# A change to a kernel

A Trainium2 kernel in Tile. Each change is traced through the code before it is run; then its result is given, and at the end why.

## The inputs

From the reference program:

~~~python
D_MODEL = 1024
BATCH = 1
SEQ = 256
DEPTH = 2
FOURIER_WIDTH = D_MODEL // 2
FOURIER_GROUPS = 4
CONV_WIDTH = D_MODEL // 2
CONV_KERNEL = 31
HEAD_DIM = 64
N_Q_HEADS = D_MODEL // HEAD_DIM
N_KV_HEADS = N_Q_HEADS // 4
WINDOW = 128
BLOCK = 128
ROPE_THETA = 10000.0
N_EXPERTS = 16
EXPERT_FF = D_MODEL
CAPACITY_FACTOR = 2
EPS = 1e-6
N_EVEN = (DEPTH + 1) // 2
N_ODD = DEPTH // 2
F32 = jnp.float32
DEPTH_2 = 1
GRID_W = 64
CTX_LEN = 256
N_MIX_GROUPS = 4
D_GROUP = D_MODEL // N_MIX_GROUPS
D_MIX = N_MIX_GROUPS * D_GROUP
A_HEADS = 4
A_QK = 32
A_V = D_GROUP // A_HEADS
Q_BLOCK = 128
ROPE_BASE = 10000.0
B_HEADS = 4
B_DIM = D_GROUP // B_HEADS
WIN_R = 8
WIN_C = 16
POOL_SIZES = (2, 4, 8, 16)
POOL_CH = D_GROUP // len(POOL_SIZES)
HY_CH = D_GROUP
HY_ORDER = 2
HY_SHORT = 3
HY_BANDS = 16
HY_EMB = 1 + 2 * HY_BANDS
HY_HIDDEN = 64
HY_SIN_FREQ = 1.0
HY_MIN_DECAY = math.log(1e-2) / 1.5
HY_MAX_DECAY = math.log(1e-2) / 0.3
N_EXPERT_GROUPS = 4
TOPK_GROUPS = 1
TOP_K = 2
def setup_inputs(seed=0):
    out = dict(first_inputs(seed))
    for name, value in second_inputs(seed + 1).items():
        if name != "x":
            out[name + "_2"] = value
    return out
def setup_inputs(seed=0):
    import zlib
    import numpy as np
    out = dict(_drawn_inputs(seed))
    spreads = {}
    factors = {'mix_norm_g': 8.0,
     'ffn_norm_g': 3.786,
     'conv_b': 3.47,
     'conv_ln_g': 8.0,
     'conv_ln_b': 8.0,
     'attn_sink': 8.0,
     'router_b': 8.0,
     'b_rpb_2': 34.04,
     'a_lambda_2': 3.678,
     'pool_scale_2': 2.865}
    for name, (base, spread) in spreads.items():
        noise = np.random.default_rng([zlib.crc32(name.encode()), seed]).standard_normal(out[name].shape)
        drawn = base * np.exp(spread * noise) if base else spread * noise
        out[name] = jnp.asarray(drawn.astype(out[name].dtype))
    for name, factor in factors.items():
        out[name] = (out[name] * factor).astype(out[name].dtype)
    return out
~~~

## The kernel

This version passes the check below. Parts that the changes do not touch are left out, as marked.

~~~python
import math
from contextlib import ExitStack, contextmanager
import numpy as np
import concourse.bass as bass
import concourse.tile as tile
from concourse import mybir
from concourse._compat import with_exitstack
F32 = mybir.dt.float32
BF16 = mybir.dt.bfloat16
I32 = mybir.dt.int32
U32 = mybir.dt.uint32
AF = mybir.ActivationFunctionType
OP = mybir.AluOpType
AX = mybir.AxisListType
PSUM = bass.MemoryType.PSUM
D = 1024
S = 256
E = 16
# ... lines 19 to 30 left out
        self.at, self.n, self.parts = {}, 0, []
# ... lines 32 to 36 left out
        self.at[name] = (self.n, w)
# ... lines 38 to 51 left out
    p.add("iota_r", np.tile(np.arange(256), (128, 1)))
# ... lines 53 to 214 left out
    for nm, w in (("fc_w_out", i["fc_w_out"][0]), ("attn_w_out", wo), ("w_out_2", i["w_out_2"][0])):
# ... lines 216 to 228 left out
        self.tiles = tiles
    def __getitem__(self, at):
        return self.tiles[at[1] // 2][(at[0], at[1] % 2) + tuple(at[2:])]
class Stream:
    def __init__(self, nc, pool, order):
        self.nc, self.pool, self.order = nc, pool, order
        self.tiles, self.freed = {}, set()
        self.issued = 0
    def pump(self):
        while self.issued < len(self.order):
# ... lines 239 to 243 left out
            for i, (key, shape) in enumerate(zip(keys, shapes)):
                v = t[:, i * SLOT:i * SLOT + int(np.prod(shape))]
                self.tiles[key] = v.rearrange("p (a b) -> p a b", a=shape[0]) if len(shape) == 2 else v
# ... lines 247 to 250 left out
    def get(self, key):
        self.pump()
        while key not in self.tiles:
            self.starved()
        return self.tiles[key]
# ... lines 256 to 258 left out
def weave(*gens):
    live = [list(g) if isinstance(g, tuple) else [g, 1] for g in gens]
    while live:
        for g in list(live):
            for _ in range(g[1]):
                try:
                    next(g[0])
# ... lines 266 to 268 left out
def run(g):
    for _ in g:
        pass
@with_exitstack
def trunk_kernel(ctx: ExitStack, tc: tile.TileContext, I: dict, O: dict):
    nc = tc.nc
    V, A, G, T = nc.vector, nc.scalar, nc.gpsimd, nc.tensor
    keep = ctx.enter_context(tc.tile_pool(name="keep", bufs=1, reuse_waits="tile"))
# ... lines 277 to 280 left out
    small = ctx.enter_context(tc.tile_pool(name="small", bufs=2))
# ... lines 282 to 287 left out
    vec = keep.tile([128, I["vec"].shape[1]], F32, name="vec")
    nc.sync.dma_start(vec, I["vec"])
    x = keep.tile([128, 2, D], F32, name="x")
# ... lines 291 to 295 left out
    def cv(name, p0=0, p1=128):
        o, w = MC.at[name]
        return cst[p0:p1, o:o + w]
# ... lines 299 to 301 left out
    ident = cv("ident")
    order = []
    def put(ap, *keys):
        if len(keys) == 1:
            order.append((keys, [ap.shape[1:]], ap))
        else:
            order.append((keys, [ap.shape[2:]] * 2, ap.rearrange("p i a b -> p (i a b)")))
# ... lines 309 to 319 left out
    def by_cols(key, cs):
        for c in cs:
            put(I[key][CHUNKS[key].index(c)], ((key, c), 0), ((key, c), 1))
    def rows_at(key, per):
        return lambda kt: st.get((key, kt // per))[:, kt % per]
    def free(key, n):
        st.done(*[(key, i) for i in range(n)])
    def experts(l, lo=0, hi=E):
# ... lines 328 to 362 left out
    for e in range(E):
        for nm in ("w1", "w3", "w2"):
# ... lines 365 to 368 left out
    for i, nm in enumerate(("c", "c2", "cx")):
        A.activation(cond[:, i], vv(nm), AF.Silu)
    both = keep.tile([128, 8, 2, 16], F32, name="cond_both")
    V.tensor_copy(both, cond[:, 1:3].rearrange("p e k -> p k e")[:, :, :, None].to_broadcast([128, 8, 2, 16]))
    ada, gqs = {}, {}
    queue_behind = []
    def ada_steps(key, cnd, bias, lo, ctx_too=False, wide=False, on_v=""):
        nm = f"{key[0]}{key[1]}"
# ... lines 377 to 381 left out
        def add_rows_(kt, w, into):
            c = cond[:, 1 if key[0] == 2 else 0, kt:kt + 1]
            for h in range(0, w.shape[-1], 1024):
# ... lines 385 to 389 left out
        def over_partitions(src, m):
            acc, n = bank(), src.shape[-1] // (128 // m)
            for q in range(128 // m):
                T.matmul(acc[m * q:m * q + m, :n], cv("ones")[:, :m], src[:, q * n:(q + 1) * n], start=True, stop=True)
            return acc
        acc = None if "s" in on_v else bank()
        for kt in range(8):
            while not st.ready((key, "ss", kt)):
                yield True
            w = st.get((key, "ss", kt))
            if acc is None:
# ... lines 401 to 410 left out
        if acc is None:
            acc = over_partitions(w0, 32)
            st.done((key, "ss", 0))
        row = small.tile([128, 512], F32, name="adrow", bufs=1)
# ... lines 415 to 436 left out
        for i in range(4):
            while not st.ready((key, "g", i)):
                yield True
            w = st.get((key, "g", i))
            for k in range(2):
                kt = 2 * i + k
                if acc is None:
# ... lines 444 to 448 left out
            if i or acc is not None:
# ... lines 450 to 452 left out
        if acc is None:
# ... lines 454 to 457 left out
    def ada_first(l, h):
        return ada_steps((l, h), lambda kt, m: cond[:, 0, kt:kt + 1].to_broadcast([128, m]), I["ada_b"][l, h], 0,
                         on_v=ON_V[l, h])
    def ada_second(h):
        if h == 0:
            cnd = lambda kt, m: both[:, kt].rearrange("p e r -> p (e r)")
        else:
            cnd = lambda kt, m: cond[:, 1, kt:kt + 1].to_broadcast([128, m])
# ... lines 466 to 468 left out
    def part(g, n):
        for _ in range(n):
            next(g)
            yield
    def fill(n=1):
        while n and fillers:
            try:
                if next(fillers[0]):
                    return True
                n -= 1
            except StopIteration:
                fillers.pop(0)
# ... lines 481 to 490 left out
    def sums(ss, b, h, src):
        junk = bank()
        A.activation(junk, src[:, b, h * 512:(h + 1) * 512], AF.Square, accum_out=ss[:, b, h:h + 1])
    def all_sums(src):
        ss = small.tile([128, 2, 2], F32, name="ss")
        for b in range(2):
            for h in range(2):
                sums(ss, b, h, src)
# ... lines 499 to 501 left out
        A.activation(spare, after, AF.Sqrt, scale=0.0)
    def inv_root(m, n=2):
        r = small.tile([128, 8], F32, name="root")[:, :n]
        t = small.tile([128, 8], F32, name="step", bufs=1)[:, :n]
# ... lines 506 to 508 left out
        V.tensor_tensor(t, t, m, op=OP.mult)
        V.scalar_tensor_tensor(r, t, 1.5, r, op0=OP.add, op1=OP.mult)
        return r
    def rstd(ss):
        r = small.tile([128, 2], F32, name="r")
        V.tensor_tensor(r, ss[:, :, 0], ss[:, :, 1], op=OP.add)
        V.tensor_scalar(r, r, 1.0 / D, EPS, op0=OP.mult, op1=OP.add)
        return inv_root(r)
    def scale_rows(n, src, r):
        V.tensor_scalar(n[:, 0], src[:, 0], r[:, 0:1], None, op0=OP.mult)
        A.activation(n[:, 1], src[:, 1], AF.Copy, scale=r[:, 1:2])
# ... lines 520 to 529 left out
    def modulate(hT, ps4, shsc):
        for d2, p in enumerate(ps4):
# ... lines 532 to 548 left out
    def gate_rows(gb, gq):
        for h in range(2):
            p = bank()
            for q in range(2):
                r = 32 * (2 * h + q)
                T.matmul(p[:, q * 256:(q + 1) * 256], ident[:, r:r + 1].to_broadcast([128, 128]), gq, start=True, stop=True)
# ... lines 555 to 560 left out
    def add_gated(acc, gb, b, h, pool, ss, tag, bufs=2):
        hs = slice(h * 512, (h + 1) * 512)
        t = pool.tile([128, 512], F32, name=tag, bufs=bufs)
        V.tensor_tensor(t, acc, gb[h], op=OP.mult)
        V.tensor_tensor(x[:, b, hs], x[:, b, hs], t, op=OP.add)
        sums(ss, b, h, x)
    def filters(spec):
        L, L2 = filter_consts(), I["fw_pack"]
        fl, fw = st.get(("fl", 0))[:, 0], st.get(("fw", 0))[:, 0]
# ... lines 570 to 574 left out
        with tc.tile_pool(name="filt", bufs=1, reuse_waits="tile") as wk:
            w3 = fc_("w3", 65)
            h = fc_("zT", 33)
            for k, w in enumerate((fc_("w1", 33), fc_("w2", 64))):
# ... lines 579 to 591 left out
            for b in range(2):
                for o in range(2):
                    p = bank()
                    T.matmul(p, h[:, b * 128:(b + 1) * 128], w3[:, o * 512:(o + 1) * 512], start=True, stop=True)
                    V.tensor_tensor(hf[:, b, o], p.rearrange("p (e c) -> p e c", e=2),
                                    dec[:, b][:, None, :].to_broadcast([128, 2, 256]), op=OP.mult)
            yield
            rn = wk.tile([128, 2, 256], F32, name="rn")
            for o in range(2):
                p = bank()
                for b in range(2):
                    sq = sd[:, o, b]
                    A.activation(sq, hf[:, b, o].rearrange("p e c -> p (e c)"), AF.Square)
                    T.matmul(p, cv("ones"), sq, start=b == 0, stop=b == 1)
# ... lines 606 to 613 left out
            for b in range(2):
                for j, op in enumerate((OP.add, OP.subtract)):
# ... lines 616 to 628 left out
    def reduce_angle(r, ang, shape, pool):
        k = pool.tile(shape, F32, name="turns", bufs=1)
        V.tensor_scalar(k, ang, 1.0 / (2 * math.pi), MAGIC, op0=OP.mult, op1=OP.add)
        V.tensor_scalar(k, k, -MAGIC, None, op0=OP.add)
        src = ang
        for c in TWO_PI:
            V.scalar_tensor_tensor(r, k, -c, src, op0=OP.mult, op1=OP.add)
            src = r
        V.tensor_scalar(r, r, PI_IN, -PI_IN, op0=OP.min, op1=OP.max)
    def mixer0():
        L0 = l0_consts()
        with tc.tile_pool(name="m0", bufs=1, reuse_waits="tile") as wk, ExitStack() as inner:
# ... lines 641 to 643 left out
            mixT = wk.tile([128, 8, S], F32, name="mixT")
# ... lines 645 to 648 left out
            tp = st.get(("tp", 0))
# ... lines 650 to 652 left out
            for dst, nm, j in ((kc[:, 0], "tc", 0), (kc[:, 1], "tc", 1), (ks[:, 0], "ts", 0), (ks[:, 1], "ts", 1), (kb, "tb0", 0)):
# ... lines 654 to 658 left out
            for _ in range(8):
                next(a00)
# ... lines 661 to 674 left out
            with tc.tile_pool(name="m0a", bufs=1, reuse_waits="tile") as wa:
                hT = wa.tile([128, 8, S], F32, name="hT")
# ... lines 677 to 686 left out
                dft = st.get(("dft", 0))
# ... lines 688 to 696 left out
            wb = inner.enter_context(tc.tile_pool(name="m0b", bufs=1, reuse_waits="tile"))
            Y = [wb.tile([128, 512], F32, name=f"Y{f}") for f in range(4)]
            for j in range(2):
                re, im = U[j], U[2 + j]
                t = wb.tile([128, 512], F32, name="yt", bufs=2)
                V.tensor_tensor(Y[j], re, kc[:, j], op=OP.mult)
                V.tensor_tensor(t, im, ks[:, j], op=OP.mult)
                V.tensor_tensor(Y[j], Y[j], t, op=OP.subtract)
                t = wb.tile([128, 512], F32, name="yt", bufs=2)
                V.tensor_tensor(Y[2 + j], im, kb if j == 0 else kc[:, 1], op=OP.mult)
                V.tensor_tensor(t, re, ks[:, j], op=OP.mult)
                V.tensor_tensor(Y[2 + j], Y[2 + j], t, op=OP.add)
            c0 = st.get(("c0", 0))
# ... lines 710 to 723 left out
            st6 = small.tile([128, 2, 6], F32, name="st6")
            mv = small.tile([128, 2, 2], F32, name="mv")
            rs = small.tile([128, 2], F32, name="rs")
            z = ug
            pc = []
            for b in range(2):
                p = bank()
                T.matmul(p, cv("ones", 0, 1), cb, start=True, stop=False)
                for f in (0, 2, 1, 3):
                    T.matmul(p, inv[:, f, b * 128:(b + 1) * 128], Y[f], start=False, stop=f == 3)
# ... lines 734 to 736 left out
            V.tensor_scalar(rs, mv[:, :, 1], EPS, None, op0=OP.add)
            rs = inv_root(rs)
            for b in range(2):
                V.tensor_scalar(z[:, b], pc[b], mv[:, b, 0:1], rs[:, b:b + 1], op0=OP.subtract, op1=OP.mult)
# ... lines 741 to 767 left out
            gb = gate_rows([wb.tile([128, 512], F32, name=f"Y{h}") for h in range(2)], gqs[0, 0])
            ss = small.tile([128, 2, 2], F32, name="ss")
# ... lines 770 to 776 left out
    def router_setup(key, rw, rb, pool):
# ... lines 778 to 780 left out
        V.tensor_tensor(w[:, :, :16], vv(rw).rearrange("p (k e) -> p k e", k=8), shsc[:, 1][:, :, None].to_broadcast([128, 8, 16]), op=OP.mult)
        p = bank()
        for kt in range(8):
            T.matmul(p[:, :16], shsc[:, 0, kt:kt + 1].to_broadcast([128, 128]), vv(rw)[:, kt * 16:kt * 16 + 16],
                     start=kt == 0, stop=kt == 7)
        bias = pool.tile([128, 16], F32, name="rbias")
        if rb is None:
# ... lines 788 to 791 left out
    def router(nT, w, bias, lg, r):
# ... lines 793 to 797 left out
        parts = small.tile([128, S], F32, name="parts", bufs=1)
        for b, copy in enumerate((V.tensor_copy, A.copy)):
            copy(parts[:, b * 128:(b + 1) * 128], p[:, b * 128:(b + 1) * 128])
        p = bank()
        for b in range(2):
            T.matmul(p[:, b * 16:b * 16 + 16], parts[:, b * 128:(b + 1) * 128], cv("sum4"), start=True, stop=True)
        for b in range(2):
            V.scalar_tensor_tensor(lg[:, b], p[:, b * 16:b * 16 + 16], r[:, b:b + 1], bias, op0=OP.mult, op1=OP.add)
        mx = small.tile([128, 2], F32, name="mx")
        V.tensor_reduce(mx, lg, axis=AX.X, op=OP.max, negate=True)
        den = small.tile([128, 2], F32, name="den")
# ... lines 809 to 811 left out
        V.tensor_tensor(lg, lg, den[:, :, None].to_broadcast([128, 2, 16]), op=OP.mult)
    def moe_ec(l, ss, side=None, last=None):
        shsc, gq = ada[l, 1], gqs[l, 1]
        with tc.tile_pool(name=f"moe{l}", bufs=1, reuse_waits="tile") as wk:
            n = wk.tile([128, 2, D], F32, name="n")
            oh = wk.tile([128, 2, 512], F32, name="oh")
            cc = wk.tile([128, 20], F32, name="cc")
            xgs = {}
            def gather(g):
                xg = xgs[g] = wk.tile([128, 8, 128], F32, name="xg", bufs=2)
                for d4 in range(2):
                    p = bank()
                    for j in range(4):
                        dt = 4 * d4 + j
                        for b in range(2):
                            T.matmul(p[:, j * 128:(j + 1) * 128], n[:, b, dt * 128:(dt + 1) * 128],
                                     oh[:, b, g * 128:(g + 1) * 128], start=b == 0, stop=b == 1)
                    for j in range(4):
                        dt = 4 * d4 + j
                        if j % 2:
                            A.activation(xg[:, dt], p[:, j * 128:(j + 1) * 128], AF.Identity,
                                         bias=shsc[:, 0, dt:dt + 1], scale=shsc[:, 1, dt:dt + 1])
                        else:
                            V.tensor_scalar(xg[:, dt], p[:, j * 128:(j + 1) * 128], shsc[:, 1, dt:dt + 1],
                                            shsc[:, 0, dt:dt + 1], op0=OP.mult, op1=OP.add)
            nT = [wk.tile([128, 8, 128], F32, name="xg", bufs=2) for _ in range(2)]
# ... lines 838 to 848 left out
            afs = [wk.tile([16, S], F32, name="hid", bufs=2) for _ in range(2)]
# ... lines 850 to 861 left out
            bd = wk.tile([128, D], F32, name="Y")[:16, :512].rearrange("p (a b) -> p a b", a=16)
            pi = bank()
            for e0, e1 in ((0, 4), (4, 16)):
                V.tensor_tensor(bd[:, e0:e1], idx[:, None, :].to_broadcast([16, e1 - e0, 32]),
                                ident[:16, e0:e1, None].to_broadcast([16, e1 - e0, 32]), op=OP.mult)
                T.matmul(pi[:, 32 * e0:32 * e1], cv("ones", 0, 16), bd[:, e0:e1].rearrange("p a b -> p (a b)"), start=True, stop=True)
                for b in range(2):
                    V.tensor_scalar(oh[:, b, 32 * e0:32 * e1], pi[:, 32 * e0:32 * e1], cv("iota_c")[:, b:b + 1], None, op0=OP.is_equal)
# ... lines 870 to 872 left out
            V.tensor_copy(rep[:, 0], vals[:, None, :].to_broadcast([16, 4, 32]))
            V.tensor_tensor(rep[:, 1], idx[:, None, :].to_broadcast([16, 4, 32]),
                            cv("m4", 0, 16).rearrange("p (a b) -> p a b", a=4), op=OP.mult)
            p = bank()
            T.matmul(p[:, 0:16], rep[:, 0].rearrange("p a b -> p (a b)"), ident[:16, :16], start=True, stop=True)
            T.matmul(p[:, 16:20], rep[:, 1].rearrange("p a b -> p (a b)"), cv("g4", 0, 16), start=True, stop=True)
            V.tensor_copy(cc, p[:, :20])
            def proj32(key, lhs):
                p = bank()
                for i in range(4):
                    w = st.get((key, i))
# ... lines 884 to 890 left out
            ss = small.tile([128, 2, 2], F32, name="ss")
            for g in range(4):
                Y = wk.tile([128, D], F32, name="Y")
                gT = wk.tile([128, S], F32, name="gT")
                V.tensor_scalar(gT, cv("iota_r"), cc[:, 16 + g:17 + g], None, op0=OP.is_equal)
                for j in range(4):
                    e = 4 * g + j
                    xg = xgs[g]
                    pg = proj32(("gate", l, e), lambda kt: xg[:, kt, 32 * j:32 * j + 32])
                    sg = wk.tile([128, 256], F32, name="sg", bufs=2)
                    A.activation(sg, pg[:, :256], AF.Silu)
                    if e == E - 1:
                        table_of_roots(sg[0:1, 0:1])
                    pu = proj32(("up", l, e), lambda kt: xg[:, kt, 32 * j:32 * j + 32])
# ... lines 905 to 912 left out
                    for q in range(4):
                        V.scalar_tensor_tensor(Y[32 * j:32 * j + 32, q * 256:(q + 1) * 256], pd[32 * q:32 * q + 32, :256],
# ... lines 915 to 917 left out
                    if j == 0 and g == 3 and last is not None:
                        fg = wk.tile([128, 2, 512], F32, name="oh")
                        g_ = I["final_norm_g"]
                        G.dma_start(fg.rearrange("p a b -> p (a b)"), bass.AP(tensor=g_.tensor, offset=g_.offset, ap=[[0, 128], [1, D]]))
                    if side and side.get(e):
                        side[e](wk)
                for b in range(2):
                    for h in range(2):
                        p = bank()
                        T.matmul(p, gT[:, b * 128:(b + 1) * 128], Y[:, h * 512:(h + 1) * 512], start=True, stop=True)
                        hs = slice(h * 512, (h + 1) * 512)
                        if g < 3 or last is None:
# ... lines 930 to 939 left out
    def rope_setup():
        pos = small.tile([128, 2], F32, name="pos")
        V.tensor_copy(pos, posi)
        ang = small.tile([128, 2, 32], F32, name="ang", bufs=1)
        for b in range(2):
            V.tensor_scalar(ang[:, b], cv("invf"), pos[:, b:b + 1], None, op0=OP.mult)
        r = small.tile([128, 2, 32], F32, name="angr", bufs=1)
        reduce_angle(r, ang, [128, 2, 32], small)
        sn = keep.tile([128, 2, 2, 32], F32, name="rsin")
        cs = keep.tile([128, 2, 32], F32, name="rcos")
# ... lines 950 to 952 left out
        V.tensor_tensor(r, r, ang, op=OP.max)
        A.activation(cs, r, AF.Sin, scale=-1.0, bias=cv("halfpi"))
# ... lines 955 to 960 left out
        return sn, cs, maskb, idb, nsink
    def mixer1(ss, rope):
        sn, cs, maskb, idb, nsink = rope
        with tc.tile_pool(name="m1", bufs=1, reuse_waits="tile") as wk:
            n = wk.tile([128, 2, D], F32, name="n")
            hT = wk.tile([128, 8, S], F32, name="hT")
            qT = wk.tile([128, 2, 4, S], F32, name="qT")
            kT = wk.tile([128, 2, S], F32, name="kT")
# ... lines 969 to 973 left out
            def rope_part(c, b, p, nh):
# ... lines 975 to 977 left out
                V.tensor_tensor(q[:, :nh].rearrange("p h u r -> p (h u) r"), p[:, :nh * 64].rearrange("p (h r) -> p h r", r=32),
                                cs[:, b][:, None, :].to_broadcast([128, 2 * nh, 32]), op=OP.mult)
                for u in range(2):
                    V.tensor_tensor(t[:, :nh, u], pv[:, :, 1 - u], sn[:, b, u][:, None, :].to_broadcast([128, nh, 32]), op=OP.mult)
# ... lines 982 to 1015 left out
            def scores(k):
# ... lines 1017 to 1024 left out
                for u in range(2):
                    T.matmul(pp[u].rearrange("p (h k) -> p h k", h=2)[:, :, out], idb,
                             maskb[:, qb, None, :].to_broadcast([128, 2, 128]), start=False, stop=True)
# ... lines 1028 to 1030 left out
                for u in range(2):
                    h0 = 4 * u + 2 * i2
                    mx = small.tile([128, 2], F32, name="amx")
                    V.tensor_reduce(mx, pp[u].rearrange("p (h k) -> p h k", h=2), axis=AX.X, op=OP.max, negate=True)
# ... lines 1035 to 1040 left out
            def values(k):
# ... lines 1042 to 1046 left out
                for u in range(2):
                    e = P.pop((k, u))
# ... lines 1049 to 1059 left out
                if i2 == 1:
                    den, nm = dens[c, qb]
                    es = small.tile([128, 8], F32, name="es")
# ... lines 1063 to 1069 left out
                    for i in range(4):
                        for u in range(2):
                            T.matmul(p[64 * u:64 * u + 64, i * 128:(i + 1) * 128],
                                     den[:, 4 * u + i:4 * u + i + 1].to_broadcast([128, 64]), ident, start=True, stop=True)
# ... lines 1074 to 1084 left out
            ss = small.tile([128, 2, 2], F32, name="ss")
# ... lines 1086 to 1094 left out
            run(project(2))
            p0 = project(0)
            next(p0), next(p0)
            turn_part(kT, 2, 0)
            run(p0)
            p1 = project(1)
            next(p1), next(p1)
            turn_q(0)
            att = attention()
            for k in range(2):
                next(att)
                next(p1)
            turn_q(1)
            for k in range(2):
                next(att)
                fill(1)
            for k in range(4):
                next(att)
                next(att)
# ... lines 1114 to 1119 left out
            run(output(1, gb))
# ... lines 1121 to 1124 left out
    def minus_lambda(lam):
        lp = small.tile([128, 2, 32], F32, name="lp", bufs=1)
        al = vv("alam").rearrange("p (a d) -> p a d", a=4)
        V.tensor_tensor(lp, al[:, 0::2], al[:, 1::2], op=OP.mult)
        l2 = small.tile([128, 2], F32, name="l2", bufs=1)
        V.tensor_reduce(l2, lp, axis=AX.X, op=OP.add)
        A.activation(l2, l2, AF.Exp)
        V.tensor_tensor(lam, l2[:, 1:2], l2[:, 0:1], op=OP.subtract)
# ... lines 1133 to 1153 left out
    def to(dst, g, scale=None):
        p = yield from g
        if scale is None:
# ... lines 1157 to 1160 left out
    def mixer2(ss, ss2, spec, hcT, kT, va, bk, bv, lam):
        hkc, hks, hkb = spec["kc"], spec["ks"], spec["kb"]
        with tc.tile_pool(name="m2", bufs=1, reuse_waits="tile") as wk:
            n = wk.tile([128, 2, D], F32, name="n")
            hT = Parts([wk.tile([128, 512], F32, name="pe", bufs=10).rearrange("p (a b) -> p a b", a=2) for _ in range(4)])
            qT = wk.tile([128, 2, S], F32, name="qT")
            bq = wk.tile([128, 2, S], F32, name="bq")
# ... lines 1168 to 1172 left out
            def temp(shape=(512,)):
                t = wk.tile([128, 512], F32, name="pe", bufs=10)
                return t if len(shape) == 1 else t.rearrange("p (a b) -> p a b", a=shape[0])
            def t4(dst, src):
                p = bank()
                for j in range(2):
                    for b in range(2):
                        T.transpose(p[:, j * 256 + b * 128:j * 256 + b * 128 + 128], src(b)[:, j * 128:(j + 1) * 128], ident)
                A.copy(dst, p.rearrange("p (j s) -> p j s", j=2))
            ms = small.tile([128, 4], F32, name="r2")
            V.tensor_tensor(ms[:, 0:2], ss[:, :, 0], ss[:, :, 1], op=OP.add)
            V.tensor_tensor(ms[:, 2:4], ss2[:, :, 0], ss2[:, :, 1], op=OP.add)
            V.tensor_scalar(ms, ms, 1.0 / D, None, op0=OP.mult)
            V.tensor_scalar(ms[:, 0:2], ms[:, 0:2], EPS, None, op0=OP.add)
            V.scalar_tensor_tensor(ms[:, 2:4], ms[:, 0:2], EPS, ms[:, 2:4], op0=OP.mult, op1=OP.add)
            rs = inv_root(ms, 4)
            r1, r2 = rs[:, 0:2], rs[:, 2:4]
# ... lines 1190 to 1193 left out
            for b in range(2):
# ... lines 1195 to 1198 left out
                ac = cv("acos").rearrange("p (b r) -> p b r", b=2)[:, b]
                asn = cv("asin").rearrange("p (b r) -> p b r", b=2)[:, b]
# ... lines 1201 to 1204 left out
                V.tensor_tensor(q.rearrange("p (h r) -> p h r", r=16), p.rearrange("p (h r) -> p h r", r=16),
                                ac[:, None, :].to_broadcast([128, 32, 16]), op=OP.mult)
                for e in range(2):
                    V.tensor_tensor(tv[:, :, e], pv[:, :, 1 - e], asn[:, None, :].to_broadcast([128, 16, 16]), op=OP.mult)
                    V.tensor_tensor(qv[:, :, e], qv[:, :, e], tv[:, :, e], op=OP.subtract if e == 0 else OP.add)
                qr.append(q)
            run(to(va[:, 2:4], toks(hT, "k", 256)))
            free(("wi", "k"), 2)
            run(to(bq, feat(hT, "q", 256), 0.125))
# ... lines 1214 to 1231 left out
            def spread(f):
                p = bank()
                for j in range(2):
                    for qb in range(2):
                        for u in range(2):
                            T.matmul(p[64 * u:64 * u + 64, j * 256 + qb * 128:j * 256 + qb * 128 + 128],
                                     f[:, qb, 2 * j + u:2 * j + u + 1].to_broadcast([128, 64]), ident, start=True, stop=True)
                return p
            steps = [(qb, j) for qb in range(2) for j in range(2)]
            def attention_a():
# ... lines 1242 to 1248 left out
                def softmax(pp, qb, j):
                    nm = small.tile([128, 4], F32, name="nm2")
                    for i in range(4):
                        V.tensor_reduce(nm[:, i:i + 1], pp[i], axis=AX.X, op=OP.max, negate=True)
                    V.tensor_scalar(nm, nm, 32 ** -0.5, None, op0=OP.mult)
                    den = small.tile([128, 4], F32, name="den2")
# ... lines 1255 to 1260 left out
                    cf = small.tile([128, 2], F32, name="cf")
# ... lines 1262 to 1266 left out
                for t in range(4):
                    softmax(scores(*steps[t]), *steps[t])
                    yield
                    attend(po, es.pop(steps[t]), va, *steps[t])
                A.copy(oa, po)
                yield
            def after_a():
# ... lines 1274 to 1277 left out
                for qb in range(2):
                    for j in range(2):
                        T.matmul(p[:, 4 * qb + 2 * j:4 * qb + 2 * j + 2], sq[:, j * 256 + qb * 128:j * 256 + qb * 128 + 128],
                                 cv("half"), start=True, stop=True)
                d8 = den0.rearrange("p b h -> p (b h)")
                s8 = small.tile([128, 8], F32, name="oss")
# ... lines 1284 to 1291 left out
            def attention_b():
                bias = st.get(("wb", 0))
# ... lines 1294 to 1303 left out
                def softmax(pp, qb, j):
                    nm = small.tile([128, 4], F32, name="nm2")
                    den = small.tile([128, 4], F32, name="den2")
                    es[qb, j] = []
                    for i in range(2):
                        at = (2 * j + i) * 384 + (2 - 2 * qb) * 64
                        V.tensor_tensor(pp[i][:, 256:], pp[i][:, 256:], bias[:, at:at + 256], op=OP.add)
                        V.tensor_reduce(nm[:, i:i + 1], pp[i], axis=AX.X, op=OP.max, negate=True)
# ... lines 1312 to 1316 left out
                for t in range(4):
# ... lines 1318 to 1320 left out
                    attend(po, es.pop(steps[t]), bv, *steps[t])
# ... lines 1322 to 1329 left out
            def short(g, j0):
                p = yield from g
                for j in range(2):
                    c = j0 + j
                    ws = vv("hsw")[:, 3 * c:3 * c + 3]
                    A.activation(hs[:, c], p[:, j], AF.Identity, bias=vv("hsb")[:, c:c + 1], scale=ws[:, 1:2])
                    V.scalar_tensor_tensor(hs[:, c, 1:], p[:, j, :255], ws[:, 0:1], hs[:, c, 1:], op0=OP.mult, op1=OP.add)
                    V.scalar_tensor_tensor(hs[:, c, :255], p[:, j, 1:], ws[:, 2:3], hs[:, c, :255], op0=OP.mult, op1=OP.add)
                yield
            def pooling():
                pm = temp((2, 256))
                mt = st.get(("pl", 0)).rearrange("p (g b t) -> p g b t", g=4, b=2)
# ... lines 1342 to 1358 left out
            def hyena():
                dft = st.get(("dft", 1))
# ... lines 1361 to 1368 left out
                def spectrum(src, o):
                    U = []
                    for h in range(2):
                        p = bank()
                        for j in range(2):
                            f = 2 * h + j
                            for b in range(2):
                                T.matmul(p[:, j * 256:(j + 1) * 256], fwd[:, b, f * 128:(f + 1) * 128], src[:, b], start=b == 0, stop=b == 1)
# ... lines 1377 to 1382 left out
                    V.tensor_tensor(re, re, t, op=OP.subtract)
# ... lines 1384 to 1391 left out
                Y = yield from spectrum(tok[:, 0], 0)
# ... lines 1393 to 1395 left out
                for b in range(2):
                    for f in range(4):
                        T.matmul(p[:, b * 256:(b + 1) * 256], inv[:, f, b * 128:(b + 1) * 128], Y[f], start=f == 0, stop=f == 3)
                V.tensor_tensor(tok[:, 1], tok[:, 1], p.rearrange("p (b c) -> p b c", b=2), op=OP.mult)
                yield
                Y = yield from spectrum(tok[:, 1], 1)
                yield
                p = bank()
                for j in range(2):
                    for f in range(4):
                        T.matmul(p[:, j * 256:(j + 1) * 256], Y[f][:, j * 128:(j + 1) * 128], inv[:, f], start=f == 0, stop=f == 3)
# ... lines 1407 to 1424 left out
            ss = small.tile([128, 2, 2], F32, name="ss")
# ... lines 1426 to 1437 left out
    def moe2(ss):
        shsc = ada[2, 1]
        with tc.tile_pool(name="moe2", bufs=1, reuse_waits="tile") as wk:
            n = wk.tile([128, 2, D], F32, name="n")
            rank = wk.tile([128, 2, 16], F32, name="rank")
            gates = wk.tile([128, 2, 16], F32, name="gates")
            cnt = wk.tile([128, 16], F32, name="cnt")
            fg = wk.tile([128, D], F32, name="fg2")
            g_ = I["final_g_2"]
            G.dma_start(fg, bass.AP(tensor=g_.tensor, offset=g_.offset, ap=[[0, 128], [1, D]]))
            sc = wk.tile([128, 2, 16], F32, name="sc")
            nT = [wk.tile([128, 8, 128], F32, name="xg", bufs=2) for _ in range(2)]
# ... lines 1450 to 1454 left out
            den = small.tile([128, 2], F32, name="den")
            sel = wk.tile([128, 2, 16], F32, name="sel")
            V.tensor_tensor(sel, sc, vv("rb2")[:, None, :].to_broadcast([128, 2, 16]), op=OP.add)
# ... lines 1458 to 1464 left out
            V.tensor_reduce(gs[:, :, 0:4], pr.rearrange("p (b g) i -> p b g i", b=2), axis=AX.X, op=OP.max)
# ... lines 1466 to 1469 left out
            em = wk.tile([128, 2, 16], F32, name="em2")
            et = wk.tile([128, 2, 16], F32, name="et2")
            def first_of(k):
                return ixf[:, :, k:k + 1].to_broadcast([128, 2, 16])
# ... lines 1474 to 1480 left out
            V.tensor_tensor(em, cv("grp")[:, None, :].to_broadcast([128, 2, 16]), first_of(0), op=OP.is_equal)
            V.tensor_scalar(et, em, -1.0, -NEG, op0=OP.add, op1=OP.mult)
            V.tensor_tensor(em, em, sel, op=OP.mult)
            V.tensor_tensor(em, em, et, op=OP.add)
            order_of(em)
            it2 = cv("iota_r")[:, None, :16].to_broadcast([128, 2, 16])
            V.tensor_tensor(one, it2, first_of(0), op=OP.is_equal)
            V.tensor_tensor(et, it2, first_of(1), op=OP.is_equal)
            V.tensor_tensor(one, one, et, op=OP.add)
            p = bank()
            T.matmul(p[:, 0:16], cv("tri"), one[:, 0], start=True, stop=True)
            T.matmul(p[:, 16:32], cv("ones"), one[:, 0], start=True, stop=False)
            T.matmul(p[:, 16:32], cv("tri"), one[:, 1], start=False, stop=True)
            T.matmul(p[:, 32:48], cv("ones"), one[:, 0], start=True, stop=False)
            T.matmul(p[:, 32:48], cv("ones"), one[:, 1], start=False, stop=True)
            V.scalar_tensor_tensor(rank.rearrange("p b e -> p (b e)"), p[:, :32], 1.0, one.rearrange("p b e -> p (b e)"),
                                   op0=OP.add, op1=OP.mult)
            V.tensor_scalar(rank, rank, -1.0, None, op0=OP.add)
            V.tensor_copy(cnt, p[:, 32:48])
            V.tensor_tensor(gates, sc, one, op=OP.mult)
            V.tensor_reduce(den, gates, axis=AX.X, op=OP.add)
            V.reciprocal(den, den)
            V.tensor_tensor(gates, gates, den[:, :, None].to_broadcast([128, 2, 16]), op=OP.mult)
            ssf = small.tile([128, 2, 2], F32, name="ss")
            tail = []
            @contextmanager
            def in_turn():
                with ExitStack() as held:
                    if tail:
                        held.enter_context(tc.issue_after(tail[-1].ins))
                    yield
            def scatter(sT, Y, k):
                for b in range(2):
                    for h in range(2):
                        p = bank()
# ... lines 1516 to 1527 stand in the diff
                        V.tensor_scalar(oh[:, b, w * i:w * i + w], it, sl[:, b:b + 1], None, op0=OP.is_equal)
                for d4 in range(2):
                    p = bank()
                    for j in range(4):
                        dt = 4 * d4 + j
                        for b in range(2):
                            last = T.matmul(p[:, j * 128:j * 128 + m], n[:, b, dt * 128:(dt + 1) * 128], oh[:, b, :m], start=b == 0, stop=b == 1)
                    for j in range(4):
                        dt = 4 * d4 + j
                        if j % 2:
                            A.activation(xg[:, dt, :m], p[:, j * 128:j * 128 + m], AF.Identity,
                                         bias=shsc[:, 0, dt:dt + 1], scale=shsc[:, 1, dt:dt + 1])
                        else:
                            V.tensor_scalar(xg[:, dt, :m], p[:, j * 128:j * 128 + m], shsc[:, 1, dt:dt + 1],
                                            shsc[:, 0, dt:dt + 1], op0=OP.mult, op1=OP.add)
# ... lines 1543 to 1549 stand in the diff
                    for i, (sl, gt) in enumerate(cols_):
                        t["last"] = V.tensor_scalar(og[:, b, w * i:w * i + w], it, sl[:, b:b + 1], gt[:, b:b + 1],
                                            op0=OP.is_equal, op1=OP.mult)
                p = bank()
                for b in range(2):
                    last = T.transpose(p[:m, b * 128:(b + 1) * 128], og[:, b, :m], ident)
                A.copy(sT[:m], p[:m, :256])
                return last
            def mlp(e, t, i, get=None):
                c, xg, last = slice(64 * i, 64 * i + 64), t["xg"], None
                rows = [slice(64 * h, 64 * h + 64) for h in range(2)]
                weights = get or (lambda nm: [st.get(((nm, e), k)) for k in range(2)])
                def up(nm):
                    w = weights(nm)
                    p = bank("u", 3)
                    for kt in range(8):
                        for h in range(2):
                            last = T.matmul(p[rows[h], :256], xg[:, kt, c], w[kt // 4][:, kt % 4, h * 256:(h + 1) * 256], start=kt == 0, stop=kt == 7)
                    if get is None:
                        free((nm, e), 2)
                    return p, last
                pg, last = up("w1")
                sg = wk.tile([128, 256], F32, name="sg", bufs=2)
                A.activation(sg, pg[:, :256], AF.Silu)
                yield last
                pu, last = up("w3")
                hid = wk.tile([128, 256], F32, name="hid", bufs=2)
                V.tensor_tensor(hid, pu[:, :256], sg, op=OP.mult)
                yield last
                pt = bank()
                for j in range(2):
# ... lines 1581 to 1587 stand in the diff
                pd = bank()
                for kt in range(4):
                    for h in range(2):
                        last = T.matmul(pd[rows[h]], hidT[:, kt % 2, rows[kt // 2]], w[kt // 2][:, kt % 2, h * 512:(h + 1) * 512], start=kt == 0, stop=kt == 3)
                if get is None:
# ... lines 1593 to 1599 stand in the diff
            keys = wk.tile([128, 3, 16], F32, name="keys")
            top = small.tile([128, 8], F32, name="top")
            at = wk.tile([128, 8], F32, name="jobat")
# ... lines 1603 to 1609 stand in the diff
                    t = ring.tile([128, 2 * SLOT], F32, name="w")
                    v = I[f"moe_{nm}_2"].rearrange("e p i k n -> p e (i k n)")
# ... lines 1612 to 1631 stand in the diff
                    job(j)
                    jobs(j + 1)
            def both_of(e0):
                return [(rank[:, :, e], gates[:, :, e]) for e in (e0, e0 + 1)]
            banks.close()
            pair_ps.append(ctx.enter_context(tc.tile_pool(name="ps2", bufs=5, space=PSUM)))
            ts = {0: {}}
            take(both_of(0), ts[0])
            way_back(both_of(0), ts[0])
            queue_behind.append(ts[0]["last"])
            fill(99)
            for k in range(3):
                V.scalar_tensor_tensor(keys[:, k], cnt, 64.5 + 64 * k, cv("iota_r")[:, 256 - 48 + 16 * k:256 - 32 + 16 * k], op0=OP.is_gt, op1=OP.mult)
            V.max(top, keys.rearrange("p k e -> p (k e)"))
            V.tensor_scalar(at, top, 0.0, None, op0=OP.is_gt)
            V.tensor_reduce(jk[:, 0:1], at, axis=AX.X, op=OP.add)
            V.tensor_copy(ji[:, 8:9], jk[0:1, 0:1])
            V.tensor_scalar(je, top, 224.0, None, op0=OP.is_ge)
            V.scalar_tensor_tensor(jk, top, 240.0, je, op0=OP.is_ge, op1=OP.add)
            V.tensor_scalar(je, top, -208.0, None, op0=OP.add)
            V.scalar_tensor_tensor(je, jk, -16.0, je, op0=OP.mult, op1=OP.add)
            V.tensor_scalar(je, je, 0.0, 15.0, op0=OP.max, op1=OP.min)
            V.tensor_scalar(jk, jk, 64.0, 64.0, op0=OP.mult, op1=OP.add)
            V.tensor_copy(ji[:, 0:8], je[0:1])
            n_jobs = nc.values_load(ji[0:1, 8:9], engines=ENGINES + (mybir.EngineType.SP,), min_val=0, max_val=JOBS,
                                    skip_runtime_bounds_check_because="a count of keys")
            prev = iter(())
            def turn_of(f):
                with in_turn():
# ... lines 1661 to 1681 stand in the diff
                    sums(ssf, b, h, x)
                    (V if b else G).tensor_tensor(n[:, b, hs], x[:, b, hs], fg[:, hs], op=OP.mult)
            r = rstd(ssf)
            for b in range(2):
                for h in range(2):
                    hs = slice(h * 512, (h + 1) * 512)
                    if h:
                        A.activation(n[:, b, hs], n[:, b, hs], AF.Copy, scale=r[:, b:b + 1])
                    else:
                        V.tensor_scalar(n[:, b, hs], n[:, b, hs], r[:, b:b + 1], None, op0=OP.mult)
                    (nc.sync if h else A).dma_start(O["out"].rearrange("o (b p) d -> p (o b) d", p=128)[:, b, hs], n[:, b, hs])
    spec = dict(kc=keep.tile([128, 2, 512], F32, name="hkc"), ks=keep.tile([128, 2, 512], F32, name="hks"),
                kb=keep.tile([128, 512], F32, name="hkb"))
    a10 = ada_first(1, 0)
    ss = mixer0()
    fill_until(lambda: (0, 1) in ada)
    fl = []
    def filter_part(n):
        def f(wk):
            if not fl:
                fl.append(filters(spec))
            for _ in range(n):
                next(fl[0])
# ... lines 1705 to 1709 left out
    with tc.tile_pool(name="pre2", bufs=1, reuse_waits="tile") as pre:
        hcT = pre.tile([128, 8, S], F32, name="hcT")
# ... lines 1712 to 1724 left out
        def context_a(wk):
            run(to(kT[:, :, :256], feat(hcT, "k", 0)))
            run(to(va[:, 0:2], toks(hcT, "k", 256)))
        def context_b(wk):
            run(to(bk[:, :, :256], feat(hcT, 2, 0)))
            run(to(bv[:, 0:2], toks(hcT, 2, 256)))
        ss2 = small.tile([128, 2, 2], F32, name="ss2")
# ... lines 1732 to 1752 left out
def kernel(**inputs):
# ... lines 1754 to 1757 left out
    ins, sent = dict(packs), {}
    for name, a in arrays.items():
        sent[f"in_{name}_dram"] = a
        ins[name] = nc.dram_tensor(f"in_{name}_dram", a.shape, mybir.dt.from_np(a.dtype), kind="ExternalInput").ap()
    out = nc.dram_tensor("out_0_dram", (1, S, D), F32, kind="ExternalOutput").ap()
# ... lines 1763 to 1766 left out
~~~

## The check

Each version is built for the chip and then run in the instruction-level simulator with its race detector on. The run must end, and the outputs must be finite and agree with the reference within bounds. A version can fail by a data race, a semaphore race, a deadlock, NaN or inf, wrong values, a read of memory that it has not written, or a refusal by the build. The simulator fills memory that was never written with NaN and refuses most reads of bytes that still belong to an earlier tile. Tile gives a tile its slot at its first write; tiles of one tag take their slots in the order in which the code first writes them, while other ready work may be reordered; a deadlock over slots is found when the kernel is built.

## Change 1, to the kernel above

~~~diff
--- before.py
+++ after.py
@@ -1516,12 +1516,13 @@
                         last = T.matmul(p, sT[:k, b * 128:(b + 1) * 128], Y[:k, h * 512:(h + 1) * 512], start=True, stop=True)
                         V.tensor_tensor(x[:, b, h * 512:(h + 1) * 512], x[:, b, h * 512:(h + 1) * 512], p, op=OP.add)
                 return last
-            def place(name, shape):
-                return wk.tile(shape, F32, name=name, bufs=2)
+            def place(name, shape, t):
+                n = t.get("own", "")
+                return wk.tile(shape, F32, name=name + n, bufs=1 if n else 2)
             def take(cols_, t, w=64):
                 m = w * len(cols_)
-                oh = t["oh"] = place("oh", [128, 2, 128])
-                xg = t["xg"] = place("xg", [128, 8, 128])
+                oh = t["oh"] = place("oh", [128, 2, 128], {})
+                xg = t["xg"] = place("xg", [128, 8, 128], {})
                 it = cv("iota_r")[:, :w]
                 for b in range(2):
                     for i, (sl, _) in enumerate(cols_):
@@ -1543,7 +1544,7 @@
                 return last
             def way_back(cols_, t, w=64):
                 m = w * len(cols_)
-                og, sT = place("ohg", [128, 2, 128]), place("sT", [128, S])
+                og, sT = place("ohg", [128, 2, 128], {}), place("sT", [128, S], t)
                 t["sT"] = sT
                 it = cv("iota_r")[:, :w]
                 for b in range(2):
@@ -1581,7 +1582,7 @@
                     last = T.transpose(pt[:, j * 128:(j + 1) * 128], hid[:, j * 128:(j + 1) * 128], ident)
                 hidT = wk.tile([128, 2, 128], F32, name="hidT", bufs=2)
                 A.copy(hidT, pt[:, :256])
-                if e in (E - 1, None):
+                if e is None:
                     table_of_roots(hidT[0:1, 0, 0:1])
                 yield last
                 w = weights("w2")
@@ -1593,7 +1594,7 @@
                     free(("w2", e), 2)
                 gq2 = gqs[2, 1]
                 if "Y" not in t:
-                    t["Y"] = place("Y", [128, D])
+                    t["Y"] = place("Y", [128, D], t)
                 for h in range(2):
                     V.tensor_tensor(t["Y"][c, h * 512:(h + 1) * 512], pd[rows[h]], gq2[rows[h]], op=OP.mult)
                 yield last
@@ -1603,7 +1604,17 @@
             jk = wk.tile([128, 8], F32, name="jobk")
             je = wk.tile([128, 8], F32, name="jobe")
             ji = wk.tile([1, 16], I32, name="jobi")
-            def job(j):
+            def job_slots(j):
+                rs = small.tile([128, 2, 2], F32, name="jobrs")
+                oe = small.tile([128, 16], F32, name="em")
+                both_ = wk.tile([128, 2, 2, 16], F32, name="jobsel")
+                V.tensor_scalar(oe, cv("iota_r")[:, :16], je[:, j:j + 1], None, op0=OP.is_equal)
+                for k, src in enumerate((rank, gates)):
+                    V.tensor_tensor(both_[:, k], src, oe[:, None, :].to_broadcast([128, 2, 16]), op=OP.mult)
+                    V.tensor_reduce(rs[:, k], both_[:, k], axis=AX.X, op=OP.add)
+                V.tensor_scalar(rs[:, 0], rs[:, 0], jk[:, j:j + 1], None, op0=OP.subtract)
+                return [(rs[:, 0], rs[:, 1])]
+            def job_weights(j):
                 e = nc.values_load(ji[0:1, j:j + 1], engines=(mybir.EngineType.SP,), min_val=0, max_val=15,
                                    skip_runtime_bounds_check_because="held between 0 and 15 above")
                 def load(nm):
@@ -1612,20 +1623,15 @@
                     nc.sync.dma_start(t, v[:, bass.ds(e, 1)].rearrange("p e n -> p (e n)"))
                     return [w.rearrange("p (a b) -> p a b", a=2 if nm == "w2" else 4) for w in (t[:, :SLOT], t[:, SLOT:])]
                 ws = {nm: load(nm) for nm in ("w1", "w3", "w2")}
-                t = {}
-                rs = small.tile([128, 2, 2], F32, name="jobrs")
-                oe = small.tile([128, 16], F32, name="em")
-                both_ = wk.tile([128, 2, 2, 16], F32, name="jobsel")
-                V.tensor_scalar(oe, cv("iota_r")[:, :16], je[:, j:j + 1], None, op0=OP.is_equal)
-                for k, src in enumerate((rank, gates)):
-                    V.tensor_tensor(both_[:, k], src, oe[:, None, :].to_broadcast([128, 2, 16]), op=OP.mult)
-                    V.tensor_reduce(rs[:, k], both_[:, k], axis=AX.X, op=OP.add)
-                V.tensor_scalar(rs[:, 0], rs[:, 0], jk[:, j:j + 1], None, op0=OP.subtract)
-                take([(rs[:, 0], rs[:, 1])], t)
-                way_back([(rs[:, 0], rs[:, 1])], t)
-                run(mlp(None, t, 0, lambda nm: ws[nm]))
+                return lambda nm: ws[nm]
+            def job(j):
+                ws, t = job_weights(j), {}
+                cs = job_slots(j)
+                take(cs, t)
+                way_back(cs, t)
+                run(mlp(None, t, 0, ws))
                 scatter(t["sT"], t["Y"], 64)
-            def jobs(j=0):
+            def jobs(j=1):
                 if j == JOBS:
                     return
                 with tc.If(n_jobs > j):
@@ -1661,21 +1667,29 @@
                     last = f()
                 if last is not None:
                     tail.append(last)
+            first_job = job_slots(0)
             for e in range(E + 1):
-                cur = mlp(e, ts[e // 2], e % 2) if e < E else iter(())
+                cur = mlp(e, ts[e // 2], e % 2) if e < E else mlp(None, ts[E // 2], 0, first_ws)
                 for g in (cur, prev, cur, prev):
                     turn_of(lambda: next(g, None))
-                if e % 2 == 0:
-                    if e + 2 < E:
-                        ts[e // 2 + 1] = {}
-                        turn_of(lambda: take(both_of(e + 2), ts[e // 2 + 1]))
+                if e % 2 == 0 and e < E:
+                    t2 = ts[e // 2 + 1] = dict(own="" if e + 2 < E else "z")
+                    cs = both_of(e + 2) if e + 2 < E else first_job
+                    turn_of(lambda: take(cs, t2))
                     if e:
                         t = ts.pop(e // 2 - 1)
                         turn_of(lambda: scatter(t["sT"], t["Y"], 128))
-                    if e + 2 < E:
-                        turn_of(lambda: way_back(both_of(e + 2), ts[e // 2 + 1]))
+                    turn_of(lambda: way_back(cs, t2))
+                    if e + 2 == E:
+                        first_ws = job_weights(0)
                 prev = cur
+            turn_of(lambda: next(prev))
+            t = ts.pop(E // 2 - 1)
+            turn_of(lambda: scatter(t["sT"], t["Y"], 128))
+            turn_of(lambda: next(prev))
             jobs()
+            t = ts.pop(E // 2)
+            scatter(t["sT"], t["Y"], 64)
             for b in range(2):
                 for h in range(2):
                     hs = slice(h * 512, (h + 1) * 512)
~~~

### Trace

1. Hunks, in the diff's order.
 - `place` gains `t`. With `own` set it makes a tag `name + n` with one buffer; else two buffers as before.
 - `take` passes `{}` for "oh" and "xg". `way_back` passes `{}` for "ohg" and `t` for "sT".
 - The root-table call is now made only for `e is None`.
 - "Y" goes through `place(..., t)`.
 - `job` is split into `job_slots` (small "jobrs", "em"; wk "jobsel"; reads `je`, `jk`, `rank`, `gates`) and `job_weights` (an SP register and three "w" ring tiles).
 - `jobs` starts at 1.
 - The main loop treats job 0 as a seventeenth MLP with tags "Yz" and "sTz". Its scatter stands after `jobs()`.

2. Python names. `n` inside `place` is local, so `take` still reads the outer `n` tile. `ts[8]` is set at e=14 (`e // 2 + 1`), and `first_ws` in the same trip by `e + 2 == E`. The conditional that names `first_ws` takes its else branch only at e=16. The lambdas over `cs`, `t2` and `t` run at once inside `turn_of`. All names are bound.

3. Trips by hand. `mlp` yields four times: w1, w3, hidT, Y.
 - e=0: cur yields 1 and 2, `prev` is empty; `take` and `way_back` for pair 1.
 - e=2: expert 2 yields 1 and 2, expert 1 yields 3 and 4; `take` for pair 2, pop(0), scatter, `way_back`.
 - e=14: expert 14 yields 1 and 2, expert 13 yields 3 and 4; `take` of job 0 into `ts[8]`, pop(6) and its scatter, `way_back` of job 0, then the weights.
 - e=15: expert 15 first half, expert 14 second half.
 - e=16: job w1, expert 15 hidT, job w3, expert 15 Y. `e < E` stops the rest.
 - After the loop: job yield 3, pop(7) and its scatter, job yield 4, jobs 1 onward, pop(8) and its scatter.
 Each pair is scattered exactly once. Pair 7's Y has both halves, since expert 15's product came at e=16.

4. Does job 0 add anything when no expert overflows? Then every key is 0, so `top` is 0. `je` at the `>= 224` compare is 0, `jk` is 0, and `je` becomes -208, clamped to 0; `jk` becomes 64. The slots are expert 0's ranks less 64. Key 208 would exist for expert 0 if its count passed 64.5, so its count is at most 64 and its ranks at most 63. Less 64, all are negative, and unselected tokens give at most -64. `is_equal` against 0..63 matches nothing. `xg` is then the shift vector, finite, while `sT` is zero, so zero is added. `ji[0]` is 0, a legal expert, so the weight load is in bounds. With one or more jobs, job 0 does what it did under the If, and `jobs(1)` tests `n_jobs > 1`. No job is lost or repeated.

5. Is every byte of job 0 written before its read? `take` with one column has m=64: it writes `oh[:, b, :64]` and `xg[:, dt, :64]`. `mlp` with i=0 reads `xg[:, kt, 0:64]`. `pg[rows[h], :256]` for h=0,1 covers all 128 partitions, so `sg`, `hid` and the transposes are full. Y rows 0..63 are written over both halves; `sT[:64]` is written by the copy. The scatter reads `Y[:64]` and `sT[:64]`. Nothing unwritten is touched.

6. Can a held tile be overwritten? "Yz" and "sTz" are allocated once, one buffer each, and read after the conditional blocks; jobs from 1 use `t = {}` and hence "Y" and "sT". `rs` of `first_job` is in "jobrs" with two buffers (`small` has bufs=2). Its last readers are `take` and `way_back` at e=14, before job 1 allocates a second and job 2 reuses the first. "jobsel" is read only inside `job_slots`.

7. Two-buffer tags at the seam. The xg of pair 6 is last read by expert 13's w3 at e=13, so the xg of job 0 can be written at e=14 beside pair 7's. `hid` of expert 15 is read at prev's third yield, before the job's second yield needs its slot. `hidT` of expert 15 is read at its fourth yield, before the job's `hidT` copy. "Y" holds pair 7 alone at the end. "sT" of pair 7 stays until the late scatter, and job 0 does not compete for its tag. The order of first writes matches the order of releases.

8. Ring slots: can the three job tiles lock out the stream? The ring's buffer count and the `pump` condition are left out. After e=14's turns the stream still needs 14w2, 15w1, 15w3, 15w2. With four buffers and all four issued, the three job tiles wait for 14w2, 15w1 and 15w3, all read at e=15. All those reads precede the job's PE turn in which the tile is needed. If 15w2 were issued after the job tiles, it would take 15w3's slot, also free by e=15. No release sits behind the job's own matmuls, and SP carries no other needed load. Four buffers or more close this; with fewer the printed lines do not show it.

9. PE edges. `in_turn` hangs each block behind `tail[-1]` on the PE. Job w1 precedes expert 15's w2 there, in code order, and nothing the job's first turn needs comes from expert 15's later turn. The job weights need `ji`, written by V before the loop. The last scatter is outside `in_turn`, but its operands and `x` are tracked by data dependencies. No cycle appears.

10. PSUM. The job uses "u" for w1 and w3, and the ordinary tag for pt and pd. Pair 7's scatter sits between the job's third and fourth yields, when pt has been copied and pd is not yet made, so no bank is held across it. Three "u" and five others make the eight banks that the Trainium skill's PSUM page gives; no new tag is added.

11. Operand legality. `job_slots` and `job_weights` hold the same instructions as before, outside an If. The DMA is issued from SP, both sides F32, so there is no cast of the kind the DMA page forbids on HWDGE. `values_load` names SP only, the engine that uses the register.

12. Activation table. The root table was preloaded after expert 15; now job 0's `hidT` does it, later than the job's Silu, so no Silu of job 0 follows. Jobs from 1 do the same. By the ScalarE page loads are placed by the compiler, so only time depends on this.

13. Space. "Yz" adds 4 KiB and "sTz" 1 KiB per partition to `moe2`. The keep, ring and small totals are partly left out, so no sum can be formed. The earlier pools `m1` and `m2` with `pre2` hold comparable amounts, which makes room plausible but unproven.

14. Values. The additions into `x` come in another order, job 0 last: rounding only. `x` is complete before `sums(ssf, ...)`, because that loop follows the last scatter in code and reads the same tile.

15. Weighing. No fault was met. The remaining doubts are 5 KiB of SBUF and the unseen ring count. The riskiest new access is the read of "Yz" and "sTz" after the conditional jobs, closed by `bufs=1 if n else 2` under a name nobody else uses. The forecast is a pass.

Verdict before the run: it passes the check (chance of passing: 86 in 100).

### Result

The version passed the check. It also gave the right result on a Trainium2 chip.

## Why change 1 passed

A near version deadlocked:

~~~text
DeadlockException: Deadlock detected!
Tile sT_8934 (needed by I-8884, BassTileConditionalBlock from kernel.py::1636) is waiting for a slot of tag 'sT' (without tag= or offset=, a tile's tag is its name) of pool 'moe2' (bufs=2); only 1 of that tag's slots is held (by sT_8729), but this control-flow block can't start until as many are free as its body uses.
If the tiles on a line above must be live at the same time, raise bufs= for their tag or give some of them another tag.
  line 1776, in kernel: with tile.TileContext(nc) as tc:
~~~

From that version to this one:

~~~diff
--- before.py
+++ after.py
@@ -1517,10 +1517,11 @@
                         V.tensor_tensor(x[:, b, h * 512:(h + 1) * 512], x[:, b, h * 512:(h + 1) * 512], p, op=OP.add)
                 return last
-            def place(name, shape):
-                return wk.tile(shape, F32, name=name, bufs=2)
+            def place(name, shape, t):
+                n = t.get("own", "")
+                return wk.tile(shape, F32, name=name + n, bufs=1 if n else 2)
             def take(cols_, t, w=64):
                 m = w * len(cols_)
-                oh = t["oh"] = place("oh", [128, 2, 128])
-                xg = t["xg"] = place("xg", [128, 8, 128])
+                oh = t["oh"] = place("oh", [128, 2, 128], {})
+                xg = t["xg"] = place("xg", [128, 8, 128], {})
                 it = cv("iota_r")[:, :w]
                 for b in range(2):
@@ -1544,5 +1545,5 @@
             def way_back(cols_, t, w=64):
                 m = w * len(cols_)
-                og, sT = place("ohg", [128, 2, 128]), place("sT", [128, S])
+                og, sT = place("ohg", [128, 2, 128], {}), place("sT", [128, S], t)
                 t["sT"] = sT
                 it = cv("iota_r")[:, :w]
@@ -1594,5 +1595,5 @@
                 gq2 = gqs[2, 1]
                 if "Y" not in t:
-                    t["Y"] = place("Y", [128, D])
+                    t["Y"] = place("Y", [128, D], t)
                 for h in range(2):
                     V.tensor_tensor(t["Y"][c, h * 512:(h + 1) * 512], pd[rows[h]], gq2[rows[h]], op=OP.mult)
@@ -1673,5 +1674,5 @@
                     turn_of(lambda: next(g, None))
                 if e % 2 == 0 and e < E:
-                    t2 = ts[e // 2 + 1] = {}
+                    t2 = ts[e // 2 + 1] = dict(own="" if e + 2 < E else "z")
                     cs = both_of(e + 2) if e + 2 < E else first_job
                     turn_of(lambda: take(cs, t2))
~~~

The easiest place to break is job 0's result, which stays live across the conditional blocks: `jobs()` runs first, and only afterwards `scatter(t["sT"], t["Y"], 64)` reads what `ts.pop(E // 2)` returned. Inside the blocks, each `job` starts with an empty `t`, so it uses the shared tags "sT" and "Y", two slots each.

The near version's message states the rule that decides the case: the control-flow block "can't start until as many are free as its body uses". There job 0 had `ts[e // 2 + 1] = {}`, so its sT came from tag "sT". One slot was held, by sT_8729, and the block still could not start. The message names no line for sT_8729, but pair 7's sT is read for the last time before `jobs()` and only job 0's is read after it, so the holder is job 0's. The block waited for a slot whose release came after the block.

Here `dict(own="" if e + 2 < E else "z")` reaches `place`, and `bufs=1 if n else 2` gives "sTz" and "Yz" one slot each. By the time of `jobs()`, pair 7's `scatter(t["sT"], t["Y"], 128)` has been written before it, so both slots of "sT" and of "Y" can be free when the block starts. Job 0's "oh", "xg" and "ohg" are read for the last time before `jobs()`, so they can stay shared.

The trace in hindsight. Steps 6 and 15 decided it: the tiles read after the conditional blocks have tags of their own. They argued from overwriting, though; the danger was a block that demands all the slots its body uses before it starts, which no step stated. Step 7's "job 0 does not compete for its tag" is the right fact without that rule.

Step 12 is true but leaves something out: each later job runs `A.activation(sg, pg[:, :256], AF.Silu)` after job 0's root preload. That costs only table loads.

Step 8 rested on the left-out ring count and step 13 on a comparison with other pools; the build settles both for this version.

To carry over. When a tile is made before a Tile conditional block and read after it but not used in it, check whether the block's body uses the same tag: the block needs all the slots its body uses at its start, so the held tile needs a tag of its own or spare slots.
